# A change to a kernel

A Trainium2 kernel in Tile for eight cores. Each change is traced through the code before it is run; then its result is given, and at the end why.

## The inputs

From the reference program:

~~~python
D_MODEL = 1024
BATCH = 1
SEQ = 512
DEPTH = 1
MIX = D_MODEL // 2
GM_CHUNK = 128
GM_GROUPS = 4
GM_GW = MIX // GM_GROUPS
CONV_WIDTH = 4
LRU_BLOCKS = 8
LRU_BW = MIX // LRU_BLOCKS
LRU_C = 8.0
N_HEADS = 8
HEAD_DIM = MIX // N_HEADS
N_KV = 2
HPG = N_HEADS // N_KV
CMP_LEN = 32
CMP_STRIDE = 16
SLC_LEN = 64
SLC_TOPN = 8
WIN = 512
Q_BLOCK = 128
NSA_Q = N_HEADS * HEAD_DIM
NSA_KV = N_KV * HEAD_DIM
POOL_WINDOWS = (2, 4, 8, 16)
POOL_GROUPS = len(POOL_WINDOWS)
POOL_GW = MIX // POOL_GROUPS
N_BRANCH = 4
N_GROUPS = 4
EXPERTS_PER_GROUP = 4
N_EXPERTS = N_GROUPS * EXPERTS_PER_GROUP
EXPERT_TOPK = 2
D_EXPERT = D_MODEL // 2
EPS = 1e-6
NEG_INF = -1e30
FORCE_SCORE = 1e6
IN_SPLITS = (MIX, MIX, MIX, MIX, NSA_Q, 6 * NSA_KV, 3 * N_HEADS, MIX, N_BRANCH * D_MODEL)
N_IN = sum(IN_SPLITS)
kernel_name = 'hybrid_gated_mixers_hier_moe'
_gather_bg = jax.vmap(jax.vmap(_gather_blocks))
~~~

The reference program's inputs, by name, type and shape, before any split over the cores:

~~~text
x: bfloat16 [1, 512, 1024]
norm1_g: bfloat16 [1, 1024]
w_in: bfloat16 [1, 1024, 7960]
gm_norm_g: bfloat16 [1, 512]
gm_ws: bfloat16 [1, 4, 128, 128]
gm_b: bfloat16 [1, 4, 128]
conv_w: bfloat16 [1, 4, 512]
conv_b: bfloat16 [1, 512]
lru_wa: bfloat16 [1, 8, 64, 64]
lru_ba: bfloat16 [1, 512]
lru_wx: bfloat16 [1, 8, 64, 64]
lru_bx: bfloat16 [1, 512]
lru_lambda: bfloat16 [1, 512]
cmp_pe: bfloat16 [1, 2, 32, 64]
cmp_w1: bfloat16 [1, 2, 2, 2048, 64]
cmp_w2: bfloat16 [1, 2, 2, 64, 64]
pool_w: bfloat16 [1, 4, 128, 128]
pool_scale: bfloat16 [1, 512]
w_branch: bfloat16 [1, 4, 512, 1024]
w_out: bfloat16 [1, 1024, 1024]
norm2_g: bfloat16 [1, 1024]
router_w_group: bfloat16 [1, 1024, 4]
router_b_group: bfloat16 [1, 4]
router_w_expert: bfloat16 [1, 1024, 16]
router_b_expert: bfloat16 [1, 16]
moe_w_gate: bfloat16 [1, 16, 1024, 512]
moe_w_up: bfloat16 [1, 16, 1024, 512]
moe_w_down: bfloat16 [1, 16, 512, 1024]
final_norm_g: bfloat16 [1024]
~~~

## The kernel

This version passes the check below.

~~~python
import ml_dtypes
import numpy as np
import concourse.bass as bass
from concourse import mybir
BF = mybir.dt.bfloat16
F16 = mybir.dt.float16
F32 = mybir.dt.float32
ACT = mybir.ActivationFunctionType
ALU = mybir.AluOpType
X = mybir.AxisListType.X
ALL = ("core_a", "core_b", "hbm")
QUAD = ("core_a", "core_b")
GROUPS = [list(range(8))]
EPS = 1e-6
NEG = -1e30
OFF = 1000.0
def input_shard_spec():
    return {
        "x": (None, ALL, None),
        "gm_norm_g": (None, ALL),
        "gm_ws": (None, QUAD, None, None),
        "gm_b": (None, QUAD, None),
        "conv_w": (None, None, ALL),
        "conv_b": (None, ALL),
        "lru_wa": (None, ALL, None, None),
        "lru_ba": (None, ALL),
        "lru_wx": (None, ALL, None, None),
        "lru_bx": (None, ALL),
        "lru_lambda": (None, ALL),
        "cmp_w1": (None, None, "core_a", None, None),
        "cmp_w2": (None, None, "core_a", None, None),
        "pool_w": (None, QUAD, None, "hbm"),
        "pool_scale": (None, ALL),
        "w_branch": (None, None, None, ALL),
    }
def const_tables():
    i = np.arange(128)
    eye = (i[:, None] == i[None, :]).astype(np.float32)
    diag = np.where(i[None, :] <= i[:, None], 0.0, NEG)
    t = (np.arange(4)[None, :, None] * 128 + i[:, None, None])
    n = np.arange(32)[None, None, :]
    cmask = np.where((16 * n + 31 <= t) & (n < 31), 0.0, NEG).reshape(128, 128)
    before = (i[:, None] < i[None, :]).astype(np.float32)
    upto = (i[:, None] <= i[None, :]).astype(np.float32)
    cb = np.concatenate([eye, diag, cmask, before, np.ones((128, 128)), upto], 1)
    iota = np.broadcast_to(i[None, :] - OFF, (128, 128))
    ch = np.concatenate([eye, iota], 1)
    pair = (i[:, None] % 64 == i[None, :] % 64).astype(np.float32)
    valid = (t[:, :, 0] >= 31).astype(np.float32)
    quad = (i[:, None] // 4 == i[None, :] // 4).astype(np.float32)
    cf = np.concatenate([pair, valid, quad], 1)
    pools = []
    for w in (2, 4, 8, 16):
        s, tt = i[:, None], i[None, :]
        inside = (s <= tt) & (s > tt - w)
        first = inside / np.minimum(tt + 1, w) - eye
        later = inside / w - eye
        corner = (s - 128 > tt - w) / w
        pools.append(np.concatenate([first, later, corner], 1))
    return (
        cb.astype(ml_dtypes.bfloat16),
        ch.astype(np.float16),
        cf.astype(np.float32),
        np.stack(pools).astype(np.float16),
    )
def kernel(tc, ins, outs):
    nc = tc.nc
    V, A, P, G, S = nc.vector, nc.scalar, nc.tensor, nc.gpsimd, nc.sync
    ins = {k: v[:] for k, v in ins.items()}
    out = outs[0]
    tb, th, tf, tp = const_tables()
    t_cb = nc.inline_tensor(tb, name="const_bf16")
    t_ch = nc.inline_tensor(th, name="const_f16")
    t_cf = nc.inline_tensor(tf, name="const_f32")
    t_cp = nc.inline_tensor(tp, name="const_pool")
    ET = mybir.EngineType
    SYNC = mybir.DependencyInfo(mybir.DependencyClass.Sync, mybir.DependencyReason.DATA)
    with (
        tc.manual_schedule(engines={ET.PE, ET.Activation, ET.DVE, ET.Pool, ET.SP}),
        tc.sbuf_pool(name="sb", bufs=1) as sb,
    ):
        def st(name, shape, dt, tag=None):
            return sb.tile(shape, dt, name=name, tag=tag or name)
        pending, issued = [], []
        def queue(dst, src):
            pending.append((dst, src))
        def pump(n, after=None, depth=800):
            for _ in range(min(n, len(pending))):
                dst, src = pending.pop(0)
                size = 1
                for d in dst.shape:
                    size *= d
                d = S.dma_start(out=dst, in_=src)
                if after is not None:
                    tc.add_manual_dep(d.ins, after.ins.name, SYNC, reason="pace the weight loads")
                ahead = size / 512
                for kb, prev in reversed(issued):
                    ahead += kb
                    if ahead > depth:
                        tc.add_manual_dep(d.ins, prev.ins.name, SYNC, reason="pace the weight loads")
                        break
                issued.append((size / 512, d))
        psp = tc.psum_pool(name="ps", bufs=1)
        psp_pool = psp.__enter__()
        def pt_(tag, shape, dt=F32):
            return psp_pool.tile(shape, dt, name="ps" + tag, tag=tag, bufs={"s": 4, "t": 1, "o": 1, "b": 2}[tag])
        x_sb = st("x_sb", [128, 512], BF)
        for h in range(2):
            S.dma_start(out=x_sb[64 * h : 64 * h + 64], in_=ins["x"][0, :, 512 * h : 512 * h + 512])
        pid = S.partition_id()
        cb = st("cb", [128, 768], BF)
        ch = st("ch", [128, 256], F16)
        cf = st("cf", [128, 260], F32)
        idb, dmask, cmask = cb[:, 0:128], cb[:, 128:256], cb[:, 256:384]
        before, ones, upto = cb[:, 384:512], cb[:, 512:640], cb[:, 640:768]
        idh, iota = ch[:, 0:128], ch[:, 128:256]
        pair, valid, quad = cf[:, 0:128], cf[:, 128:132], cf[:, 132:260]
        perm = st("perm", [128, 2, 2, 128], F32)
        hc = st("hc", [128, 5], F32)
        V.memset(hc[:, 0:1], -0.5)
        V.memset(hc[:, 1:2], EPS)
        V.memset(hc[:, 2:4], 1.0)
        V.memset(hc[:, 4:5], EPS / 256)
        nhalf, epsc, epsu = hc[:, 0:1], hc[:, 1:2], hc[:, 4:5]
        A.activation(out=hc[:, 3:4], in_=hc[:, 2:3], func=ACT.Sqrt)
        A.dma_start(out=cf[:], in_=t_cf[:, :])
        def gain(name, src, eng):
            g = st(name, [128, 512], BF)
            for h in range(2):
                eng.dma_start(
                    out=g[64 * h : 64 * h + 64], in_=src[:, 512 * h : 512 * h + 512].to_broadcast([64, 512])
                )
            return g
        g1 = gain("g1", ins["norm1_g"], A)
        A.dma_start(out=ch[:], in_=t_ch[:, :])
        hi = slice(64, 128)
        rec = st("rec", [128, 515], F16)
        hid = st("hid", [128, 32], F16)
        vcD = st("vcD", [128, 4, 64], F16)
        prm = st("prm", [10, 128], BF)
        G.memset(rec[hi, 0:3], 0.0)
        G.memset(hid[:, 31:32], 0.0)
        G.memset(prm[:], 0.0)
        G.memset(vcD[:], 0.0)
        G.memset(perm[:], 0.0)
        w1 = st("w1", [128, 32, 128], BF)
        V.memset(w1[0:64, :, 64:128], 0.0)
        V.memset(w1[64:128, :, 0:64], 0.0)
        win = ins["w_in"][0].rearrange("(k p) n -> p k n", p=128)
        wT = st("wT", [128, 8, 4, 2, 64], BF)
        wM = st("wM", [128, 8, 324], BF)
        wmg = st("wmg", [128, 8, 4, 128], BF)
        kvg = S.snap((pid // 4) * 64)
        c64 = S.snap(pid * 64)
        c128 = S.snap(pid * 128)
        def wload(dst, base, var, n):
            queue(dst, win[:, :, bass.ds(var + base, n)])
        wload(wT[:, :, 1, 0], 2048, c64, 64)
        wload(wT[:, :, 1, 1], 1536, c64, 64)
        wload(wT[:, :, 2, 0], 2560 + 256, kvg, 64)
        wload(wT[:, :, 2, 1], 2560 + 512, kvg, 64)
        pump(4, depth=9999)
        queue(cb[:], t_cb[:, :])
        pump(1, depth=9999)
        per = st("per", [32, 2, 64], BF)
        ws = st("ws", [128, 128], BF)
        wax = st("wax", [128, 2, 64], BF)
        wload(wM[:, :, 0:64], 2560 + 384, kvg, 64)
        wload(wM[:, :, 64:128], 2560 + 640, kvg, 64)
        wload(wM[:, :, 128:192], 512, c64, 64)
        wload(wM[:, :, 192:320], 3352, S.snap((pid // 2) * 128), 128)
        wload(wM[:, :, 320:323], 3328, S.snap(pid * 3), 3)
        queue(wax[hi, 0], ins["lru_wa"][0, 0])
        queue(wax[hi, 1], ins["lru_wx"][0, 0])
        queue(ws[:], ins["gm_ws"][0, 0])
        queue(per[:], ins["cmp_pe"][0].rearrange("c l d -> l c d"))
        wload(wT[:, :, 3, 0], 2560, kvg, 64)
        wload(wT[:, :, 3, 1], 2560 + 128, kvg, 64)
        for c in range(2):
            queue(w1[64 * c : 64 * c + 64, :, 64 * c : 64 * c + 64], ins["cmp_w1"][0, c, 0].rearrange("(l d) e -> d l e", d=64))
        w2 = st("w2", [128, 64], BF)
        queue(w2[:], ins["cmp_w2"][0].rearrange("c g e d -> (c g e) d"))
        wload(wT[:, :, 0, 0], 0, c64, 64)
        wload(wT[:, :, 0, 1], 1024, c64, 64)
        pband = st("pband", [128, 384], F16)
        queue(pband[:], t_cp[bass.ds(S.snap(pid // 2), 1)].rearrange("o p f -> (o p) f"))
        pw = st("pw", [128, 64], BF)
        queue(pw[:], ins["pool_w"][0, 0])
        gb = st("gb", [64, 128], BF)
        queue(gb[:], ins["gm_b"][0].to_broadcast([64, 128]))
        for n in (3, 1, 0, 2):
            wload(wmg[:, :, n], 3864 + 1024 * n, c128, 128)
        wb = st("wb", [128, 4, 4, 128], BF)
        for n in (3, 1, 0, 2):
            queue(wb[:, n], ins["w_branch"][0, n].rearrange("(p q) d -> p q d", q=4))
        n_mix = len(pending)
        wo = st("wo", [128, 8, 1024], BF)
        wov = ins["w_out"][0].rearrange("(k p) d -> p k d", p=128)
        for k in range(8):
            queue(wo[:, k : k + 1], wov[:, k : k + 1])
        n_out = len(pending) - n_mix
        g2 = st("g2", [128, 512], BF)
        g3 = st("g3", [128, 256], BF)
        for h in range(2):
            queue(g2[64 * h : 64 * h + 64], ins["norm2_g"][:, 512 * h : 512 * h + 512].to_broadcast([64, 512]))
        for c in range(4):
            queue(g3[c:128:4], ins["final_norm_g"].unsqueeze(0)[:, 256 * c : 256 * c + 256].to_broadcast([32, 256]))
        wr = st("wr", [128, 8, 20], BF)
        queue(wr[:, :, 0:4], ins["router_w_group"][0].rearrange("(k p) g -> p k g", p=128))
        queue(wr[:, :, 4:20], ins["router_w_expert"][0].rearrange("(k p) g -> p k g", p=128))
        br = st("br", [64, 20], BF)
        queue(br[:, 0:4], ins["router_b_group"].to_broadcast([64, 4]))
        queue(br[:, 4:20], ins["router_b_expert"].to_broadcast([64, 16]))
        n_small = len(pending) - n_mix - n_out
        wg = st("wg", [128, 2, 8, 512], BF)
        wu = st("wu", [128, 2, 8, 512], BF)
        wd = st("wd", [128, 2, 4, 1024], BF)
        e0, e1 = S.snap(pid * 2), S.snap(pid * 2 + 1)
        ev = [bass.ds(e0, 1), bass.ds(e1, 1)]
        for e in range(2):
            for w, nm in ((wg, "moe_w_gate"), (wu, "moe_w_up")):
                v = ins[nm][0, ev[e]].rearrange("o (k p) f -> p (o k) f", p=128)
                for k in range(0, 8, 2):
                    queue(w[:, e, k : k + 2], v[:, k : k + 2])
        for e in range(2):
            v = ins["moe_w_down"][0, ev[e]].rearrange("o (k p) f -> p (o k) f", p=128)
            for k in range(4):
                queue(wd[:, e, k : k + 1], v[:, k : k + 1])
        def rms(srcs, tag, tot, scale=1.0, hidden=None, up=1.0, pairs=pair):
            sq = st("sq" + tag, [128, 512], F32, "sq")
            ss = st("ss" + tag, [128, len(srcs)], F32)
            w = srcs[0].shape[1]
            for j, src in enumerate(srcs):
                A.activation(
                    out=sq[:, w * j : w * j + w], in_=src, func=ACT.Square, scale=scale, accum_out=ss[:, j : j + 1]
                )
            for j in range(len(srcs)):
                P.matmul(tot[:], pairs, ss[:, j : j + 1], start=j == 0, stop=j == len(srcs) - 1)
            if hidden:
                hidden()
            rs = st("rs" + tag, [128, 2], F32)
            A.activation(out=rs[:, 0:1], in_=tot[:], func=ACT.Sqrt, scale=1.0 / 1024 / up**2, bias=epsc if up == 1.0 else epsu)
            V.reciprocal(rs[:, 1:2], rs[:, 0:1])
            return rs[:, 1:2]
        hn = st("hn", [128, 512], F16)
        rs1 = rms([x_sb[:]], "1", pt_("s", [128, 1]))
        V.scalar_tensor_tensor(hn[:], x_sb[:], rs1, g1[:], ALU.mult, ALU.mult)
        hp = pt_("s", [128, 4, 128], F16)
        for k in range(4):
            P.transpose(hp[:, k], hn[:, 128 * k : 128 * k + 128], idh)
        hT = st("hT", [128, 8, 64], F16)
        for j, nm in enumerate(("conv_b", "lru_ba", "lru_bx", "lru_lambda")):
            A.dma_start(out=prm[4 + j : 5 + j, 64:128], in_=ins[nm])
        A.dma_start(out=prm[0:4, 64:128], in_=ins["conv_w"][0])
        A.dma_start(out=prm[8:9, 0:64], in_=ins["gm_norm_g"])
        A.dma_start(out=prm[9:10, 0:64], in_=ins["pool_scale"])
        A.activation(out=hc[:, 3:4], in_=hc[:, 2:3], func=ACT.Softplus)
        ready = V.tensor_copy(
            out=hT[:].rearrange("p (h k) t -> p k h t", h=2), in_=hp[:].rearrange("p k (h t) -> p k h t", h=2)
        )
        H = st("H", [128, 8, 8, 64], F16)
        with tc.collective(replica_groups=GROUPS, shared_outs=[H[:]], sems=2) as cc:
            incs = [
                cc.remote_dma_broadcast_einops(
                    H[:, 4 * j : 4 * j + 4], hT[:, 4 * j : 4 * j + 4], remote_sem=cc.sems[j],
                    repeat="R p k f -> S p k R f",
                )
                for j in range(2)
            ]
            for j in range(2):
                cc.wait_inc(cc.sems[j], incs[j], acquire=[H[:, 4 * j : 4 * j + 4]])
        Hk = [H[:, k].rearrange("p r t -> p (r t)") for k in range(8)]
        warm = pt_("t", [128, 256])
        for k in range(14):
            P.matmul(warm[:], idh, ch[:], start=True, stop=True)
        pump(n_mix, after=ready)
        def proj(j, p=None, ks=range(8)):
            p = p or pt_("b", [128, 512])
            for k in ks:
                P.matmul(p[:], wT[:, k, j].rearrange("p a b -> p (a b)"), Hk[k], start=k == 0, stop=k == 7)
            return p
        pB = proj(1, ks=range(4))
        pC = proj(2, ks=range(4))
        proj(1, pB, range(4, 8))
        qT = st("qT", [128, 512], F16)
        A.mul(qT[0:64], pB[0:64], 0.125)
        V.tensor_copy(out=qT[64:128], in_=qT[0:64])
        A.copy(out=rec[hi, 3:515], in_=pB[hi])
        prp = pt_("s", [128, 10], BF)
        P.transpose(prp[:], prm[:], idb[0:10, 0:10])
        lf = st("lf", [128, 10], F32)
        V.tensor_copy(out=lf[:], in_=prp[:])
        lb = st("lb", [128, 5], F32)
        V.tensor_scalar(lb[hi, 0:2], lf[hi, 5:7], 0.5, None, ALU.mult)
        A.activation(out=lb[hi, 2:3], in_=lf[hi, 7:8], func=ACT.Softplus, scale=-1.0)
        cw = st("cw", [128, 4, 64], BF)
        V.tensor_tensor(
            cw[hi], idb[hi, 64:128].unsqueeze(1).to_broadcast([64, 4, 64]),
            lf[hi, 0:4].unsqueeze(2).to_broadcast([64, 4, 64]), ALU.mult,
        )
        V.tensor_scalar(lb[hi, 3:4], lb[hi, 2:3], -4.0, None, ALU.mult)
        V.tensor_scalar(lb[hi, 4:5], lb[hi, 2:3], 4.0, None, ALU.mult)
        gmn, psc = lf[0:64, 8:9], lf[0:64, 9:10]
        A.activation(out=hc[:, 3:4], in_=hc[:, 2:3], func=ACT.Exp)
        proj(2, pC, range(4, 8))
        kT = st("kT", [128, 512], F16)
        V.tensor_copy(out=kT[:], in_=pC[:])
        yT = pt_("o", [64, 512])
        nmx = st("nmx", [128, 4, 2], F32)
        rsum = st("rsum", [128, 4, 3], F32)
        coef = st("coef", [128, 4, 3], F32)
        gt = st("gt", [128, 4, 3], F32)
        M = st("M", [128, 4, 324], F16)
        sS, pr, pT = {}, {}, {}
        def scores(i):
            n = 128 * (i + 1)
            sS[i] = [pt_("s", [128, 512]) for a in range(2)]
            for a in range(2):
                lo = slice(64 * a, 64 * a + 64)
                P.matmul(
                    sS[i][a][:, 0:n], qT[lo, 128 * i : n], kT[lo, 0:n], start=True, stop=False, skip_group_check=True
                )
            for a in range(2):
                P.matmul(sS[i][a][:, n - 128 : n], idb, dmask, start=False, stop=True, skip_group_check=True)
            for a in range(2):
                V.tensor_reduce(nmx[:, i, a : a + 1], sS[i][a][:, 0:n], X, ALU.max, negate=True)
        def expo(i):
            n = 128 * (i + 1)
            pr[i] = [sb.tile([128, 512], F16, name="pr%d" % a, bufs=2) for a in range(2)]
            for a in range(2):
                A.activation(
                    out=pr[i][a][:, 0:n], in_=sS[i][a][:, 0:n], func=ACT.Exp, bias=nmx[:, i, a : a + 1],
                    accum_out=rsum[:, i, 1 + a : 2 + a],
                )
        def gates(i):
            A.activation(out=gt[:, i], in_=M[:, i, 320:323], func=ACT.Tanh, scale=0.5)
        def weigh(i):
            n = 128 * (i + 1)
            V.reciprocal(coef[:, i, 1:3], rsum[:, i, 1:3])
            V.scalar_tensor_tensor(coef[:, i, 1:3], gt[:, i, 1:3], 1.0, coef[:, i, 1:3], ALU.add, ALU.mult)
            for a in range(2):
                V.tensor_scalar(pr[i][a][:, 0:n], pr[i][a][:, 0:n], coef[:, i, 1 + a : 2 + a], None, ALU.mult)
        def flip(i, eng):
            tp = pt_("t", [128, 2, 4, 128], F16)
            for a in range(2):
                for j in range(i + 1):
                    P.transpose(tp[:, a, j], pr[i][a][:, 128 * j : 128 * j + 128], idh)
            pT[i] = sb.tile([128, 2, 4, 128], F16, name="pT", bufs=2)
            (A.copy if eng is A else V.tensor_copy)(out=pT[i][:, :, 0 : i + 1], in_=tp[:, :, 0 : i + 1])
        P.matmul(yT[:], vcD[:, 0], Hk[0], start=True, stop=False, skip_group_check=True)
        def pv(i):
            for a in range(2):
                for j in range(i + 1):
                    P.matmul(
                        yT[:, 128 * i : 128 * i + 128], M[:, j, 64 * a : 64 * a + 64], pT[i][:, a, j],
                        start=False, stop=False, skip_group_check=True,
                    )
        def tokens(i, eng):
            p = pt_("b", [128, 324])
            for k in range(8):
                P.matmul(p[:, 0:323], Hk[k][:, 128 * i : 128 * i + 128], wM[:, k, 0:323], start=k == 0, stop=k == 7)
            (A.copy if eng is A else V.tensor_copy)(out=M[:, i, 0:323], in_=p[:, 0:323])
        tg = [st("tg%d" % n, [128, 512], F16) for n in range(4)]
        gate_ps = {}
        def branch_gate(n, tag="b", act=True):
            p = pt_(tag, [128, 512])
            for k in range(8):
                P.matmul(p[:], wmg[:, k, n], Hk[k], start=k == 0, stop=k == 7)
            gate_ps[n] = p
            if act:
                gate_tanh(n)
        def gate_tanh(n):
            A.activation(out=tg[n][:], in_=gate_ps[n][:], func=ACT.Tanh, scale=0.5)
        xcp = pt_("b", [128, 512])
        for k in range(4):
            P.matmul(xcp[hi], cw[hi, k], rec[hi, k : k + 512], start=k == 0, stop=k == 3)
        xc = st("xc", [128, 512], F16)
        A.activation(out=xc[hi], in_=xcp[hi], func=ACT.Identity, bias=lf[hi, 4:5])
        scores(0)
        scores(1)
        expo(0)
        tokens(0, V)
        expo(1)
        rp, ip = pt_("b", [128, 512]), pt_("b", [128, 512])
        P.matmul(rp[hi], wax[hi, 0], xc[hi], start=True, stop=True)
        P.matmul(ip[hi], wax[hi, 1], xc[hi], start=True, stop=True)
        tr, ti = st("tr", [128, 512], F32), st("ti", [128, 512], F32)
        A.activation(out=tr[hi], in_=rp[hi], func=ACT.Tanh, bias=lb[hi, 0:1], scale=0.5)
        A.activation(out=ti[hi], in_=ip[hi], func=ACT.Tanh, bias=lb[hi, 1:2], scale=0.5)
        gates(0)
        weigh(0)
        scores(2)
        tokens(1, V)
        flip(0, V)
        expo(2)
        gates(1)
        weigh(1)
        la, lt = st("la", [128, 512], F32), st("lt", [128, 512], F32)
        A.activation(out=la[hi], in_=tr[hi], func=ACT.Exp, bias=lb[hi, 3:4], scale=lb[hi, 3:4])
        A.activation(out=lt[hi], in_=tr[hi], func=ACT.Tanh, bias=lb[hi, 4:5], scale=lb[hi, 4:5])
        a2 = st("a2", [128, 512], F32)
        G.tensor_tensor(a2[hi], la[hi], la[hi], ALU.mult)
        G.tensor_tensor(a2[hi], a2[hi], lt[hi], ALU.mult)
        G.tensor_tensor(a2[hi], a2[hi], lt[hi], ALU.add)
        scores(3)
        tokens(2, V)
        pv(0)
        flip(1, V)
        V.scalar_tensor_tensor(ti[hi], ti[hi], 1.0, xc[hi], ALU.add, ALU.mult)
        gates(2)
        weigh(2)
        expo(3)
        pD = proj(3)
        kc = st("kc", [128, 2, 32, 16], F16)
        pDv = pD[:].rearrange("p (n l) -> p n l", l=16)
        A.copy(out=kc[:, 0, 0:31], in_=pDv[:, 0:31])
        V.tensor_copy(out=kc[:, 1, 0:31], in_=pDv[:, 1:32])
        pv(1)
        flip(2, V)
        wsp = pt_("s", [128, 128], BF)
        P.transpose(wsp[:], ws[:], idb)
        wsT = st("wsT", [128, 128], BF)
        pep = pt_("s", [128, 32], BF)
        P.transpose(pep[:], per[:].rearrange("l c d -> l (c d)"), idb[0:32, 0:32])
        V.tensor_copy(out=kc[:, :, 31], in_=pep[:].rearrange("p (j l) -> p j l", j=2))
        V.tensor_tensor(wsT[:], wsp[:], upto, ALU.mult)
        for x in range(2):
            for c in range(2):
                V.tensor_copy(
                    out=perm[:, x, c].rearrange("k (t h c) -> k h t c", h=2, c=2)[:, :, :, c],
                    in_=idh.rearrange("k (h x t) -> k h x t", h=2, x=2)[:, :, x],
                )
        tokens(3, V)
        pv(2)
        A.activation(out=a2[hi], in_=a2[hi], func=ACT.Sqrt)
        hq = pt_("s", [128, 512])
        for l in range(32):
            P.matmul(hq[:, 0:32], w1[:, l], kc[:, l // 16, :, l % 16], start=l == 0, stop=l == 31)
        pA = proj(0)
        hb = st("hb", [128, 1], F32)
        V.tensor_copy(out=hb[:], in_=hq[:, 31:32])
        A.activation(out=hid[:, 0:31], in_=hq[:, 0:31], func=ACT.Gelu_apprx_tanh, bias=hb[:])
        gates(3)
        weigh(3)
        vg = st("vg", [128, 4, 64], F16)
        A.activation(out=vg[:], in_=M[:, :, 128:192], func=ACT.Gelu_apprx_tanh)
        flip(3, V)
        pdp = pt_("b", [128, 512])
        for i in range(4):
            sl = slice(128 * i, 128 * i + 128)
            xd = M[:, i, 192:320]
            P.matmul(pdp[:, sl], xd, pband[:, 0:128] if i == 0 else pband[:, 128:256], start=True, stop=i == 0)
            if i:
                P.matmul(pdp[:, sl], M[:, i - 1, 192:320], pband[:, 256:384], start=False, stop=True)
        kcp = pt_("s", [128, 512])
        P.matmul(kcp[0:64, 0:32], w2[0:64], hid[0:64], start=True, stop=True)
        kcT = st("kcT", [64, 32], F16)
        hid4 = st("hid4", [128, 4, 32], F16)
        V.tensor_copy(out=hid4[64:128], in_=hid[64:128].unsqueeze(1).to_broadcast([64, 4, 32]))
        V.tensor_copy(out=kcT[:], in_=kcp[0:64, 0:32])
        branch_gate(3, act=False)
        vcp = pt_("s", [128, 64])
        P.matmul(vcp[:], hid4[64:128].rearrange("p a b -> p (a b)"), w2[64:128], start=True, stop=True)
        vsq = st("vsq", [128, 4, 64], F32)
        vss = st("vss", [128, 4], F32)
        V.tensor_tensor(vsq[:], vg[:], vg[:], ALU.mult)
        V.tensor_reduce(vss[:], vsq[:], X, ALU.add)
        vsa = st("vsa", [128, 8, 4], F32)
        vr = st("vr", [128, 4], F32)
        with tc.collective(replica_groups=GROUPS, shared_outs=[vsa[:]], sems=1) as cc:
            inc = cc.remote_dma_broadcast_einops(vsa[:], vss[:], remote_sem=cc.sems[0], repeat="R p f -> S p R f")
            cc.wait_inc(cc.sems[0], inc, acquire=[vsa[:]])
        V.scalar_tensor_tensor(ti[hi], a2[hi], 0.5, ti[hi], ALU.mult, ALU.mult)
        pd = st("pd", [128, 512], F16)
        V.tensor_copy(out=pd[:], in_=pdp[:])
        ug = st("ug", [128, 512], F16)
        A.activation(out=ug[:], in_=pA[:], func=ACT.Gelu_apprx_tanh)
        scp = pt_("s", [128, 4, 32])
        P.matmul(scp[:].rearrange("p i n -> p (i n)"), idb, cmask, start=True, stop=False, skip_group_check=True)
        for i in range(4):
            P.matmul(
                scp[:, i], qT[0:64, 128 * i : 128 * i + 128], kcT[:], start=False, stop=i == 3, skip_group_check=True
            )
        pv(3)
        cmx = st("cmx", [128, 4], F32)
        V.tensor_reduce(cmx[:], scp[:], X, ALU.max)
        csb = st("csb", [128, 4, 32], F32)
        V.tensor_tensor(csb[:], scp[:], cmx[:].unsqueeze(2).to_broadcast([128, 4, 32]), ALU.subtract)
        ydp = pt_("s", [64, 512])
        P.matmul(ydp[:], pw[:], pd[:], start=True, stop=True)
        yd = st("yd", [64, 512], F16)
        cpr = st("cpr", [128, 4, 32], F16)
        A.activation(out=cpr[:], in_=csb[:], func=ACT.Exp)
        gate_tanh(3)
        A.mul(yd[:], ydp[:], psc)
        branch_gate(1)
        branch_gate(2, "s")
        hs = st("hs", [128, 512], F32)
        V.tensor_tensor_scan(hs[hi], la[hi], ti[hi], 0.0, ALU.mult, ALU.add)
        for i in range(4):
            V.tensor_copy(out=vcD[32 * i : 32 * i + 32, i], in_=vcp[32 * i : 32 * i + 32])
        V.tensor_reduce(vr[:], vsa[:].rearrange("p r i -> p i r"), X, ALU.add)
        V.tensor_scalar(vr[:], vr[:], 1.0 / 512, EPS, ALU.mult, ALU.add)
        G.tensor_tensor(vr[:], vr[:], nhalf.to_broadcast([128, 4]), ALU.pow)
        yab = st("yab", [128, 512], F16)
        V.tensor_tensor(yab[hi], ug[hi], hs[hi], ALU.mult)
        V.tensor_reduce(rsum[:, :, 0], cpr[:], X, ALU.add)
        V.reciprocal(coef[:, :, 0], rsum[:, :, 0])
        V.scalar_tensor_tensor(coef[:, :, 0], gt[:, :, 0], 1.0, coef[:, :, 0], ALU.add, ALU.mult)
        V.tensor_tensor(coef[:, :, 0], coef[:, :, 0], valid, ALU.mult)
        V.tensor_tensor(cpr[:], cpr[:], coef[:, :, 0:1].to_broadcast([128, 4, 32]), ALU.mult)
        vn = st("vn", [128, 4, 64], F16)
        V.tensor_tensor(vn[:], vg[:], vr[:].unsqueeze(2).to_broadcast([128, 4, 64]), ALU.mult)
        cptp = pt_("s", [128, 128], F16)
        P.transpose(cptp[:], cpr[:].rearrange("p i n -> p (i n)"), idh)
        cpt = st("cpt", [128, 128], F16)
        V.tensor_copy(out=cpt[:], in_=cptp[:])
        for i in range(4):
            P.matmul(
                yT[:, 128 * i : 128 * i + 128], vcD[:, i], cpt[:], start=False, stop=True, skip_group_check=True
            )
        yc = st("yc", [64, 512], F16)
        V.tensor_scalar(yc[:], yT[:], 0.5, None, ALU.mult)
        acc = st("acc", [128, 512], F32)
        mrg = st("mrg", [128, 8, 64], F16)
        last = []
        def branch(n, tag, first=False, final=False):
            p = pt_(tag, [128, 512])
            for q in range(4):
                P.matmul(p[:], wb[:, n, q], Y[n][:, q], start=q == 0, stop=q == 3)
            if first:
                V.scalar_tensor_tensor(acc[:], tg[n][:], 1.0, p[:], ALU.add, ALU.mult)
            else:
                prod = sb.tile([128, 512], F32, name="prod", bufs=2)
                V.scalar_tensor_tensor(prod[:], tg[n][:], 1.0, p[:], ALU.add, ALU.mult)
                dst = mrg[:].rearrange("p s t -> p (s t)") if final else acc[:]
                last.append(V.tensor_tensor(dst, acc[:], prod[:], ALU.add))
        pump(n_out + n_small)
        pump(3)
        Y = [st("Y%d" % n, [128, 4, 512], F16) for n in range(4)]
        with tc.collective(replica_groups=GROUPS, shared_outs=[y[:] for y in Y], sems=4) as cc:
            incs = {}
            def send_y(n, src):
                incs[n] = cc.remote_dma_broadcast_einops(
                    Y[n][:], src, remote_sem=cc.sems[n], repeat="R (p q) f -> S (R p) q f", sizes=dict(q=4)
                )
            send_y(3, yd[:])
            send_y(1, yab[hi])
            send_y(2, yc[:])
            mxp = pt_("s", [64, 512])
            for i in range(4):
                P.matmul(mxp[:, 128 * i : 128 * i + 128], vn[:, i], wsT[:], start=True, stop=True)
            mx = st("mx", [64, 4, 128], F32)
            V.scalar_tensor_tensor(
                mx[:], mxp[:].rearrange("p (i t) -> p i t", i=4), gmn,
                gb[:].unsqueeze(1).to_broadcast([64, 4, 128]), ALU.mult, ALU.add,
            )
            mixed = V.tensor_tensor(yab[0:64], mx[:].rearrange("p i t -> p (i t)"), ug[0:64], ALU.mult)
            send_y(0, yab[0:64])
            for n in (3, 1, 2, 0):
                cc.wait_inc(cc.sems[n], incs[n], acquire=[Y[n][:]])
        pump(5, after=mixed)
        branch(3, "b", first=True)
        branch(1, "b")
        branch_gate(0, "s")
        branch(2, "s")
        branch(0, "b", final=True)
        A.activation(out=hc[:, 3:4], in_=hc[:, 2:3], func=ACT.Sqrt)
        psp.__exit__(None, None, None)
        psp = tc.psum_pool(name="ps2", bufs=1, reuse_waits="tile")
        psp_pool = psp.__enter__()
        def ps(shape, dt=F32, tag="b"):
            return psp_pool.tile(shape, dt, name="ps" + tag, tag=tag, bufs={"b": 6, "m": 2}[tag])
        def keep_warm(n):
            w = ps([128, 256])
            for _ in range(n):
                P.matmul(w[:], idh, ch[:], start=True, stop=True)
        MT = st("MT", [128, 8, 64], F16)
        with tc.collective(replica_groups=GROUPS, shared_outs=[MT[:]], sems=1) as cc:
            inc = cc.remote_dma_broadcast_einops(MT[:], mrg[:], remote_sem=cc.sems[0], rearrange="R p S f -> S p R f")
            cc.wait_inc(cc.sems[0], inc, acquire=[MT[:]])
        keep_warm(14)
        po = ps([128, 512])
        for h in range(2):
            r = slice(64 * h, 64 * h + 64)
            for rep in range(2):
                P.matmul(po[r], idb[r, r], x_sb[r], start=rep == 0, stop=False, skip_group_check=True)
        for k in range(8):
            for h in range(2):
                P.matmul(
                    po[64 * h : 64 * h + 64], MT[:, k], wo[:, k, 512 * h : 512 * h + 512],
                    start=False, stop=k == 7, skip_group_check=True,
                )
        pump(4, after=last[-1])
        hg = st("hg", [128, 512], F16)
        rs2 = rms([po[:]], "2", ps([128, 1]), 0.5, hidden=lambda: V.scalar_tensor_tensor(hg[:], po[:], 0.5 / 16, g2[:], ALU.mult, ALU.mult), up=16.0)
        h2 = st("h2", [128, 512], F32, "a2")
        A.mul(h2[:], po[:], 0.5)
        A.activation(out=hc[:, 3:4], in_=hc[:, 2:3], func=ACT.Exp)
        tn = st("tn", [128, 512], F16)
        V.tensor_scalar(tn[:], hg[:], rs2, None, ALU.mult)
        T = st("T", [128, 4, 2, 512], F16, "wmg")
        C = st("C", [128, 4, 2], F32)
        taken = st("taken", [128, 4, 16], BF)
        with tc.collective(replica_groups=GROUPS, shared_outs=[T[:], C[:], taken[:]], sems=3) as cc:
            inc = 0
            for h in range(2):
                inc += cc.remote_dma_broadcast_einops(
                    T[:, :, h], tn[64 * h : 64 * h + 64], remote_sem=cc.sems[0],
                    repeat="R (q p) f -> S (R p) q f", sizes=dict(q=4),
                )
            ttp = ps([128, 4, 128], F16)
            for k in range(4):
                P.transpose(ttp[:, k], hg[:, 128 * k : 128 * k + 128], idh)
            tt = st("tt", [128, 4, 2, 64], F16)
            V.tensor_copy(out=tt[:].rearrange("p k h t -> p (k h t)"), in_=ttp[:].rearrange("p k t -> p (k t)"))
            lgp = ps([64, 20])
            for k in range(8):
                P.matmul(lgp[:], tt[:, k % 4, k // 4], wr[:, k], start=k == 0, stop=k == 7)
            lg = st("lg", [64, 20], F32)
            V.scalar_tensor_tensor(lg[:], lgp[:], rs2[0:64], br[:], ALU.mult, ALU.add)
            r1 = st("r1", [64, 8], F32)
            V.tensor_reduce(r1[:, 0:1], lg[:, 0:4], X, ALU.max, negate=True)
            eg = st("eg", [64, 4], F32)
            A.activation(out=eg[:], in_=lg[:, 0:4], func=ACT.Exp, bias=r1[:, 0:1], accum_out=r1[:, 2:3])
            ngm = st("ngm", [64, 4], F32)
            V.tensor_scalar(ngm[:], lg[:, 0:4], r1[:, 0:1], 0.0, ALU.add, ALU.not_equal)
            em = st("em", [64, 16], F32)
            V.scalar_tensor_tensor(
                em[:].rearrange("p (g e) -> p g e", g=4), ngm[:].unsqueeze(2).to_broadcast([64, 4, 4]), NEG,
                lg[:, 4:20].rearrange("p (g e) -> p g e", g=4), ALU.mult, ALU.add,
            )
            top = st("top", [64, 8], F32)
            V.max(top[:], em[:])
            A.activation(out=r1[:, 4:5], in_=top[:, 0:1], func=ACT.Exp, scale=-1.0, bias=top[:, 1:2])
            cmb = st("cmb", [64, 16], F32)
            cm2 = st("cm2", [64, 16], F32)
            V.tensor_scalar(cmb[:], em[:], top[:, 0:1], None, ALU.is_equal)
            V.tensor_scalar(r1[:, 5:6], r1[:, 4:5], 1.0, r1[:, 2:3], ALU.add, ALU.mult)
            V.tensor_scalar(cm2[:], em[:], top[:, 1:2], r1[:, 4:5], ALU.is_equal, ALU.mult)
            V.reciprocal(r1[:, 6:7], r1[:, 5:6])
            V.tensor_tensor(cmb[:], cmb[:], cm2[:], ALU.add)
            gone = V.tensor_scalar(cmb[:], cmb[:], r1[:, 6:7], None, ALU.mult)
            inc2 = cc.remote_dma_broadcast_einops(
                C[:], cmb[:], remote_sem=cc.sems[1], rearrange="R (q p) (S e) -> S (R p) q e", sizes=dict(q=4, e=2)
            )
            picks = st("picks", [64, 16], BF)
            V.tensor_scalar(picks[:], cmb[:], 0.0, None, ALU.is_gt)
            inc3 = cc.remote_dma_broadcast_einops(
                taken[:], picks[:], remote_sem=cc.sems[2], repeat="R (q p) e -> S (R p) q e", sizes=dict(q=4)
            )
            cc.wait_inc(cc.sems[0], inc, acquire=[T[:]])
            cc.wait_inc(cc.sems[1], inc2, acquire=[C[:]])
            cc.wait_inc(cc.sems[2], inc3, acquire=[taken[:]])
        pump(99, after=gone)
        sums = [ps([128, 256], tag="m") for x in range(2)]
        def to_quarters(src, start, xc):
            for x, c in xc:
                P.matmul(
                    sums[x][:], perm[:, x, c], src[:, 256 * c : 256 * c + 256],
                    start=start and c == 0, stop=False, skip_group_check=True,
                )
        to_quarters(h2, True, [(0, 0), (0, 1), (1, 0)])
        msk = st("msk", [128, 4, 2], BF)
        V.tensor_scalar(msk[:], C[:], 0.0, None, ALU.is_gt)
        cw16 = st("cw16", [128, 4, 2], F16)
        pos = ps([128, 4, 2])
        P.matmul(
            pos[:].rearrange("p q e -> p (q e)"), before, msk[:].rearrange("p q e -> p (q e)"),
            start=True, stop=False, skip_group_check=True,
        )
        for j in range(3):
            P.matmul(
                pos[:, j + 1 : 4], ones, msk[:, j : j + 1].to_broadcast([128, 3 - j, 2]),
                start=False, stop=j == 2, skip_group_check=True,
            )
        to_quarters(h2, True, [(1, 1)])
        pm = st("pm", [128, 4, 2], F16)
        V.scalar_tensor_tensor(pm[:], msk[:], -OFF, pos[:], ALU.mult, ALU.add)
        sel = st("sel", [128, 4, 2, 128], F16, "la")
        for q in range(4):
            V.tensor_tensor(
                sel[:, q], iota.unsqueeze(1).to_broadcast([128, 2, 128]),
                pm[:, q].unsqueeze(2).to_broadcast([128, 2, 128]), ALU.is_equal,
            )
        V.tensor_copy(out=cw16[:], in_=C[:])
        XT = st("XT", [128, 8, 2, 128], F16, "Y0")
        first = [ps([128, 256]) for k in range(4)]
        for q in range(4):
            for k in range(4):
                P.matmul(
                    first[k][:], T[:, q, 0, 128 * k : 128 * k + 128], sel[:, q].rearrange("p e s -> p (e s)"),
                    start=q == 0, stop=q == 3,
                )
        for k in range(4):
            (V.tensor_copy if k % 2 else A.copy)(out=XT[:, k].rearrange("p e s -> p (e s)"), in_=first[k][:])
        for k2 in range(2, 4):
            p = ps([128, 2, 256])
            for kk in range(2):
                k = 2 * k2 + kk
                for q in range(4):
                    P.matmul(
                        p[:, kk], T[:, q, k // 4, 128 * (k % 4) : 128 * (k % 4) + 128],
                        sel[:, q].rearrange("p e s -> p (e s)"), start=q == 0, stop=q == 3,
                    )
            (V.tensor_copy if k2 % 2 else A.copy)(
                out=XT[:, 2 * k2 : 2 * k2 + 2].rearrange("p k e s -> p k (e s)"), in_=p[:]
            )
        selT = st("selT", [128, 2, 4, 128], F16, "tr")
        wsl = st("wsl", [128, 2], F32)
        wsp2 = ps([128, 2])
        for e in range(2):
            p = ps([128, 4, 128], F16)
            for q in range(4):
                P.transpose(p[:, q], sel[:, q, e], idh)
                P.matmul(wsp2[:, e : e + 1], sel[:, q, e], cw16[:, q, e : e + 1], start=q == 0, stop=q == 3)
            (V.tensor_copy if e else A.copy)(out=selT[:, e], in_=p[:])
        V.tensor_scalar(wsl[:], wsp2[:], 0.5, None, ALU.mult)
        cntp = ps([1, 16])
        for q in range(4):
            P.matmul(cntp[:], ones[:, 0:1], taken[:, q], start=q == 0, stop=q == 3)
        cnt = st("cnt", [1, 1], mybir.dt.int32)
        V.tensor_reduce(cnt[:], cntp[:], X, ALU.max)
        hd = st("hd", [128, 2, 4, 128], BF, "lt")
        o = st("o", [128, 2, 2, 512], BF, "Y1")
        for e in range(2):
            pg, pu = ps([128, 4, 128]), ps([128, 4, 128])
            for f in range(4):
                for k in range(8):
                    P.matmul(pg[:, f], wg[:, e, k, 128 * f : 128 * f + 128], XT[:, k, e], start=k == 0, stop=k == 7)
            for f in range(4):
                for k in range(8):
                    P.matmul(pu[:, f], wu[:, e, k, 128 * f : 128 * f + 128], XT[:, k, e], start=k == 0, stop=k == 7)
            sg = sb.tile([128, 4, 128], F32, name="sg", bufs=2)
            A.activation(out=sg[:], in_=pg[:], func=ACT.Tanh, scale=0.5)
            V.scalar_tensor_tensor(sg[:], sg[:], 1.0, pg[:], ALU.add, ALU.mult)
            V.tensor_tensor(hd[:, e], sg[:], pu[:], ALU.mult)
        for h in range(2):
            for e in range(2):
                p = ps([128, 512])
                for f in range(4):
                    P.matmul(p[:], hd[:, e, f], wd[:, e, f, 512 * h : 512 * h + 512], start=f == 0, stop=f == 3)
                if e:
                    V.tensor_scalar(o[:, e, h], p[:], wsl[:, e : e + 1], None, ALU.mult)
                else:
                    A.mul(o[:, e, h], p[:], wsl[:, e : e + 1])
        def overflow():
            full = ps([128, 4, 16])
            P.matmul(
                full[:].rearrange("p q e -> p (q e)"), before, taken[:].rearrange("p q e -> p (q e)"),
                start=True, stop=False, skip_group_check=True,
            )
            for j in range(3):
                P.matmul(
                    full[:, j + 1 : 4], ones, taken[:, j : j + 1].to_broadcast([128, 3 - j, 16]),
                    start=False, stop=j == 2, skip_group_check=True,
                )
            late = st("late", [128, 4, 16], BF)
            V.tensor_scalar(late[:], full[:], 128.0, None, ALU.is_ge)
            S.dma_start(out=lated[:, :], in_=late[:].rearrange("p q e -> p (q e)"))
            mine = st("mine", [64, 16], BF)
            S.dma_start(
                out=mine[:], in_=lated[bass.ds(S.snap(pid * 16), 16), :].rearrange("p (q e) -> q p e", q=4)
            )
            V.scalar_tensor_tensor(cmb[:], cmb[:], 0.5, mine[:], ALU.mult, ALU.mult)
            tnp = ps([128, 4, 128], F16)
            for k in range(4):
                P.transpose(tnp[:, k], tn[:, 128 * k : 128 * k + 128], idh)
            V.tensor_copy(out=tt[:].rearrange("p k h t -> p k (h t)"), in_=tnp[:])
            ex = st("ex", [128, 512], F32, "tg2")
            V.memset(ex[:], 0.0)
            with tc.For_i(0, 16, 1) as e:
                for w, nm in ((wg, "moe_w_gate"), (wu, "moe_w_up"), (wd, "moe_w_down")):
                    S.dma_start(out=w[:, 0], in_=ins[nm][0, bass.ds(e, 1)].rearrange("o (k p) f -> p (o k) f", p=128))
                pg, pu = ps([64, 512]), ps([64, 512])
                for p, w in ((pg, wg), (pu, wu)):
                    for k in range(8):
                        P.matmul(p[:], tt[:, k % 4, k // 4], w[:, 0, k], start=k == 0, stop=k == 7)
                sg = st("sgo", [64, 512], F32, "sq")
                A.activation(out=sg[:], in_=pg[:], func=ACT.Tanh, scale=0.5)
                V.scalar_tensor_tensor(sg[:], sg[:], 1.0, pg[:], ALU.add, ALU.mult)
                V.tensor_tensor(sg[:], sg[:], pu[:], ALU.mult)
                ho = st("ho", [64, 512], BF, "tg0")
                V.tensor_scalar(ho[:], sg[:], cmb[:, 0:1], None, ALU.mult)
                V.tensor_copy(out=cm2[:, 0:15], in_=cmb[:, 1:16])
                V.tensor_copy(out=cmb[:, 0:15], in_=cm2[:, 0:15])
                hop = ps([128, 4, 64], BF)
                for f in range(4):
                    P.transpose(hop[:, f], ho[:, 128 * f : 128 * f + 128], idb[0:64, 0:64])
                hoT = st("hoT", [128, 4, 64], BF, "tg1")
                V.tensor_copy(out=hoT[:], in_=hop[:])
                p = ps([128, 512])
                for h in range(2):
                    for f in range(4):
                        P.matmul(
                            p[64 * h : 64 * h + 64], hoT[:, f], wd[:, 0, f, 512 * h : 512 * h + 512],
                            start=f == 0, stop=f == 3, skip_group_check=True,
                        )
                V.tensor_tensor(ex[:], ex[:], p[:], ALU.add)
            to_quarters(ex, False, [(0, 0), (0, 1), (1, 0), (1, 1)])
        lated = nc.dram_tensor("lated", [128, 64], BF)
        most = nc.values_load(cnt[0:1, 0:1], min_val=0, max_val=512)
        O = st("O", [128, 2, 8, 256], BF, "H")
        op = [st("op%d" % x, [128, 2, 4, 256], BF, "Y%d" % (2 + x)) for x in range(2)]
        fg = st("fg", [128, 2, 256], BF)
        F = st("F", [128, 2, 8, 256], BF, "wT")
        with tc.collective(replica_groups=GROUPS, shared_outs=[O[:], F[:]], sems=4) as cc:
            inco, incf = [], []
            for x in range(2):
                for h in range(2):
                    for q in range(2):
                        p = ps([128, 2, 256])
                        for e in range(2):
                            P.matmul(
                                p[:].rearrange("p c f -> p (c f)"), selT[:, e, 2 * x + q], o[:, e, h],
                                start=e == 0, stop=e == 1,
                            )
                        if x and h and q:
                            A.copy(out=op[x][:, q, 2], in_=p[:, 0])
                            V.tensor_copy(out=op[x][:, q, 3], in_=p[:, 1])
                        else:
                            (V.tensor_copy if q else A.copy)(out=op[x][:, q, 2 * h : 2 * h + 2], in_=p[:])
                inco.append(
                    sum(
                        cc.remote_dma_broadcast_einops(
                            O[64 * q : 64 * q + 64, x], op[x][:, q], remote_sem=cc.sems[x],
                            rearrange="R (S p) c f -> S (p c) R f",
                        )
                        for q in range(2)
                    )
                )
            with tc.If(most > 128):
                overflow()
            A.activation(out=hc[:, 3:4], in_=hc[:, 2:3], func=ACT.Sqrt)
            for x in range(2):
                cc.wait_inc(cc.sems[x], inco[x], acquire=[O[:, x]])
                for r in range(8):
                    P.matmul(sums[x][:], idb, O[:, x, r], start=False, stop=r == 7, skip_group_check=True)
                rs3 = rms([sums[x][:]], "3%d" % x, ps([128, 1]), pairs=quad)
                V.scalar_tensor_tensor(fg[:, x], sums[x][:], rs3, g3[:], ALU.mult, ALU.mult)
                incf.append(
                    cc.remote_dma_broadcast_einops(
                        F[:, x], fg[:, x], remote_sem=cc.sems[2 + x], repeat="R p f -> S p R f",
                    )
                )
            for x in range(2):
                cc.wait_inc(cc.sems[2 + x], incf[x], acquire=[F[:, x]])
        ov = out[0].rearrange("(r x t) (c f) -> x (t c) r f", x=2, t=32, c=4)
        for x in range(2):
            S.dma_start(out=ov[x], in_=F[:, x])
        psp.__exit__(None, None, None)
~~~

## The check

Each version is built for the chip and then run in the instruction-level simulator with its race detector on. The run must end, and the outputs must be finite and agree with the reference within bounds. A version can fail by a data race, a semaphore race, a deadlock, NaN or inf, wrong values, a read of memory that it has not written, or a refusal by the build. The simulator fills memory that was never written with NaN and refuses most reads of bytes that still belong to an earlier tile. Tile gives a tile its slot at its first write; tiles of one tag take their slots in the order in which the code first writes them, while other ready work may be reordered; a deadlock over slots is found when the kernel is built. The race detector takes semaphore waits and drains, with what follows from them, as order. Queue order serves between TensorE's matmuls and transposes, except in the row-tile case below; on another engine it does not order a compute instruction's write after an earlier compute instruction's read, whatever the distance. It also counts as data races, when nothing orders them, two engines on one PSUM bank and 32-partition quadrant, reads included; two matmuls from different row tiles of one tiling mode into one bank and quadrant; and two Pool instructions in which different Q7 cores both read or both write the same 16 partitions, the cores being counted from each operand's start partition. A wait on an engine's compute instruction covers its earlier compute instructions. Most reads of SBUF or PSUM bytes last written under another tensor's name are refused, padding included.

## Change 1, to the kernel above

~~~diff
--- before.py
+++ after.py
@@ -2,6 +2,7 @@
 import numpy as np
 import concourse.bass as bass
 from concourse import mybir
+from concourse.libnrt import PhysicalAddress, get_dma_mask_from_physical, logical_to_physical_core_id
 BF = mybir.dt.bfloat16
 F16 = mybir.dt.float16
 F32 = mybir.dt.float32
@@ -660,7 +661,8 @@
                     sums[x][:], perm[:, x, c], src[:, 256 * c : 256 * c + 256],
                     start=start and c == 0, stop=False, skip_group_check=True,
                 )
-        to_quarters(h2, True, [(0, 0), (0, 1), (1, 0)])
+        to_quarters(h2, True, [(0, 0), (0, 1), (1, 0), (1, 1)])
+        keep_warm(1)
         msk = st("msk", [128, 4, 2], BF)
         V.tensor_scalar(msk[:], C[:], 0.0, None, ALU.is_gt)
         cw16 = st("cw16", [128, 4, 2], F16)
@@ -674,7 +676,7 @@
                 pos[:, j + 1 : 4], ones, msk[:, j : j + 1].to_broadcast([128, 3 - j, 2]),
                 start=False, stop=j == 2, skip_group_check=True,
             )
-        to_quarters(h2, True, [(1, 1)])
+        keep_warm(3)
         pm = st("pm", [128, 4, 2], F16)
         V.scalar_tensor_tensor(pm[:], msk[:], -OFF, pos[:], ALU.mult, ALU.add)
         sel = st("sel", [128, 4, 2, 128], F16, "la")
@@ -805,7 +807,7 @@
         fg = st("fg", [128, 2, 256], BF)
         F = st("F", [128, 2, 8, 256], BF, "wT")
         with tc.collective(replica_groups=GROUPS, shared_outs=[O[:], F[:]], sems=4) as cc:
-            inco, incf = [], []
+            inco = []
             for x in range(2):
                 for h in range(2):
                     for q in range(2):
@@ -838,14 +840,21 @@
                     P.matmul(sums[x][:], idb, O[:, x, r], start=False, stop=r == 7, skip_group_check=True)
                 rs3 = rms([sums[x][:]], "3%d" % x, ps([128, 1]), pairs=quad)
                 V.scalar_tensor_tensor(fg[:, x], sums[x][:], rs3, g3[:], ALU.mult, ALU.mult)
-                incf.append(
-                    cc.remote_dma_broadcast_einops(
-                        F[:, x], fg[:, x], remote_sem=cc.sems[2 + x], repeat="R p f -> S p R f",
+            for arm in tc.SwitchCoreId([ET.Pool]):
+                rank = arm.logical % 8
+                chip = [logical_to_physical_core_id(arm.logical - rank + r, arm.node_id_4) for r in range(8)]
+                root = PhysicalAddress.from_phys(chip[0], node_id=arm.node_id_4)
+                for x in range(2):
+                    cc.remote_dma(
+                        F[:, x, rank], fg[:, x], remote_sem=cc.sems[2 + x], pid=root.pnc, routing_id=root.rid,
+                        dma_engine_mask=get_dma_mask_from_physical(chip[rank], chip[0]),
                     )
-                )
+                if rank == 0:
+                    inc = sum(get_dma_mask_from_physical(c, chip[0]).bit_count() for c in chip)
+                    for x in range(2):
+                        cc.wait_inc(cc.sems[2 + x], inc, acquire=[F[:, x]])
+        ov = out[0].rearrange("(r x t) (c f) -> x (t c) r f", x=2, t=32, c=4)
+        with tc.If(pid == 0):
             for x in range(2):
-                cc.wait_inc(cc.sems[2 + x], incf[x], acquire=[F[:, x]])
-        ov = out[0].rearrange("(r x t) (c f) -> x (t c) r f", x=2, t=32, c=4)
-        for x in range(2):
-            S.dma_start(out=ov[x], in_=F[:, x])
+                S.dma_start(out=ov[x], in_=F[:, x])
         psp.__exit__(None, None, None)
~~~

### Trace

1. Hunks in order.
 - (a) Imports `PhysicalAddress`, `get_dma_mask_from_physical`, `logical_to_physical_core_id`; no memory.
 - (b) `to_quarters(h2, True, ...)` takes all four pairs at once, and `keep_warm(1)` follows; touches `sums` (tag "m") and one new tag "b" tile.
 - (c) The later `to_quarters(h2, True, [(1, 1)])` becomes `keep_warm(3)`; a second new tag "b" tile.
 - (d) `incf` is dropped.
 - (e) The broadcast of `fg[:, x]` into `F` becomes, after the x loop, a `SwitchCoreId([ET.Pool])` with one `remote_dma` per x to the root; only rank 0 waits on `cc.sems[2]` and `cc.sems[3]`.
 - (f) The output DMAs go under `tc.If(pid == 0)`.

2. Accumulation order of `sums`. The flag is `start=start and c == 0`. Trips: (0,0) start on `sums[0]`, (0,1) accumulates, (1,0) start on `sums[1]`, (1,1) accumulates. Does any start clear the wrong bank? Each tag "m" tile is [128, 256] fp32, 1 KiB, padded to its own bank, so (1,0) clears only the bank of `sums[1]`. The order of the four matmuls is the same as before; (1,1) merely moves ahead of the `pos` group, whose start is in another bank. Later users, `idb` against `O[:, x, r]` with start=False and the overflow's `to_quarters(ex, False, ...)`, come after both. The values are unchanged.

3. Is `h2` ready for the earlier (1,1)? It is written whole by `A.mul(h2[:], po[:], 0.5)`, and (0,0) already reads columns 0:256 of that same instruction's output, and (0,1) columns 256:512. The same writer covers (1,1). `h2` takes tag "a2", whose earlier tile's readers lie in the mixer part. Closed.

4. Slots of tag "b", six banks, beside two of tag "m", eight in all. First writes in order: warm-up w0 in slot 0, `po` 1, rms total 2, `ttp` 3, `lgp` 4, new w1 5, `pos` 0, new w2 2, `first[0..3]` the remaining four. Does a later tile reuse `po` while it is read? The readers of `po` are the square, `hg` and `h2`. (0,0) needs `h2`, and `hg` precedes the normalised rows. The slot's release also waits for all accessors. Then the three-deep demand: of the k2=2 and k2=3 tiles one takes the slot of `pos`, after `pm` has read it, and that reader waits on no later matmul; the other takes that of w2, which has no reader. No cycle appears.

5. Are w1 and w2 legal and initialised? `P.matmul(w[:], idh, ch[:], start=True, stop=True)` writes [128, 256] fp32 from fp16 `ch`, loaded at the beginning. Nobody reads the product. Repeats in one bank are from one full row tile in queue order, which serves for TensorE. Neighbours `before`/`ones` matmuls are in the `pos` bank. In (c) `pos` is read by V while w2 is written in another bank, so there is no bank collision.

6. Shape of the new transfer. `fg[:, x]` is [128, 256] bf16, and `F[:, x, rank]` of F [128, 2, 8, 256] is [128, 256]. The old pattern "R p f -> S p R f" put rank R at `F[:, x, R]`, the same place. For x=0 rank 0 writes block 0, rank 3 block 3, rank 7 block 7; x=1 the second half. All 16 blocks of the root's F are written once each and do not overlap.

7. Who writes `fg` before it is sent? `V.scalar_tensor_tensor(fg[:, x], ...)` for both x precedes the switch, so Tile makes the Pool arm depend on V. The arm issues the DMA from Pool, a plain same-dtype copy between SBUFs.

8. Semaphore totals. For the root, `inc` sums `get_dma_mask_from_physical(c, chip[0]).bit_count()` over the eight cores, and each sender uses that mask for its own transfer. Does the sum match the arrivals? The Trainium skill on DMA engines says that each participating engine posts a strongly ordered +1 after its data; with a mask of m engines the total is the sum of the m, its own share included. The root's wait is for exactly all of them, so no intermediate value can satisfy it. Sems 2 and 3 are separate per x, so x=0 arrivals cannot fill x=1's count.

9. Can a sender write into the root's F before the root gave its "wT" slot up? F is in `shared_outs`, as before. Besides, each sender's `fg` needs all eight `O` blocks, the root's among them, and the root sends its `O` only inside the same collective, after its MoE; the last reader of `wT` is `proj(0)`, far before that through the exchange chain. Closed.

10. Does a rank other than 0 wait for something that never arrives? Its arm has two sends and no wait on sems 2 or 3, and nothing increments those there. Rank 0 waits on sends which each rank issues without condition on rank 0's wait. No cycle. The lines of the collective's exit are not printed; no outcome rests on them.

11. Read of F. `with tc.If(pid == 0)` restricts `S.dma_start(out=ov[x], in_=F[:, x])` to the core that performed `acquire=[F[:, x]]`. The Pool wait in the arm must order SP; the acquire names F, and the If comes after the switch, so the read depends on it. `pid` is a value from `S.partition_id()`, and only SP instructions stand in the If body; whether the condition must live on other engines is not shown. `arm.logical % 8 == 0` picks the same core as pid 0 for a group of eight starting at a multiple of 8.

12. Outputs of cores 1 to 7 stay unwritten. Is that a fault? `out` has no sharding entry, and every core earlier wrote the same whole tensor. Whether the check reads core 0's copy or every copy is not in the printed lines. Core 0's copy is complete: r=0..7, x=0..1, all tokens and columns.

13. Weighing. The PSUM changes close by bank count and slot order, and the gather closes by count and placement. Riskiest is the root's read of F, closed by `cc.wait_inc(cc.sems[2 + x], inc, acquire=[F[:, x]])`. Open remain the SP-only `pid` in the If and the unwritten copies on seven cores; neither follows as a failure from the code. The forecast is a pass, with that reserve.

Verdict before the run: it passes the check (chance of passing: 64 in 100).

### Result

The version passed the check.

## Why change 1 passed

A near version read memory that it had not written, or went out of bounds:

~~~text
concourse.bass_interp.WorkerFailure: Worker process crashed during simulation: 2 (exit code 1), 3 (exit code 1), 4 (exit code 1), 5 (exit code 1), 6 (exit code 1), 7 (exit code 1), 8 (exit code 1)
Worker 2 raised RuntimeError: Attempt to read data for sbuf tensor F_1146 (id: 142) accessed memory that's potentially conflicting with
- wT_134 (line 84, id: 18)
(The other workers' errors are in this exception's `raised`, and on stderr.)
~~~

From that version to this one:

~~~diff
--- before.py
+++ after.py
@@ -855,5 +855,6 @@
                         cc.wait_inc(cc.sems[2 + x], inc, acquire=[F[:, x]])
         ov = out[0].rearrange("(r x t) (c f) -> x (t c) r f", x=2, t=32, c=4)
-        for x in range(2):
-            S.dma_start(out=ov[x], in_=F[:, x])
+        with tc.If(pid == 0):
+            for x in range(2):
+                S.dma_start(out=ov[x], in_=F[:, x])
         psp.__exit__(None, None, None)
~~~

The easiest break is the read of `F` on cores that nobody sends to. Each core calls `cc.remote_dma(F[:, x, rank], ...)` with the root's `pid`, so all 16 blocks, 8 ranks times 2 values of x, land only in the root's `F`. `F` is declared with tag "wT", so on the other seven cores its bytes were last written as the projection weights `wT`. The check's rule decides: most reads of bytes last written under another tensor's name are refused, this DMA's among them.

The line that keeps this right is `with tc.If(pid == 0):` around `S.dma_start(out=ov[x], in_=F[:, x])`. The near version issued that DMA on every core. Its message shows the result: worker 2 read `F_1146` over bytes of `wT_134`, and workers 2 to 8 crashed while worker 1 is not listed. That the other six hit the same pair is likely.

On the root, `acquire=[F[:, x]]` makes the later read wait for all eight senders' counts. By the tools' settled behaviour, `cc.wait_inc` by default executes nothing itself; the DMA that reads `F` waits. The wait alone cannot protect the other cores, because it does not write `F` there.

On a chip. No chip run of this version is shown, and a pass in the simulator leaves that open.

The trace in hindsight. Step 11 decided it: the If limits the read to the core that receives. It did not say what the others' `F` holds, which is the near version's fault, and step 13 credits the `cc.wait_inc` line as the closing one instead of the If.

Step 11 is false in "The Pool wait in the arm must order SP": no Pool wait exists by default; the SP read of `F` itself waits for the count. Step 10 is false in "nothing increments those there": the join pads the other arms up to the largest announced total.

The slot walk of step 4 recounts correctly, `pos` in 0 and the second warm tile in 2. The result settles both reserves of step 13 for this check: the SP-only condition and the seven unwritten copies.

To carry over. When a broadcast becomes a send to one root, check that every read of the receive buffer is confined to the root, above all where that buffer shares a tag with an earlier tile. A declared wait does not fill it on the other cores.
